# A change to a kernel

A Trainium2 kernel in raw Bass. Each change is traced through the code before it is run; then its result is given, and at the end why.

## The inputs

From the reference program:

~~~python
D_MODEL = 1024
BATCH = 1
SEQ = 1024
DEPTH = 1
N_MIXERS = 2
N_ATTN_LAYERS = (DEPTH + N_MIXERS - 1) // N_MIXERS
N_SSM_LAYERS = DEPTH // N_MIXERS
ATTN_HEAD_DIM = 64
ATTN_HEADS = D_MODEL // ATTN_HEAD_DIM
Q_BLOCK = 128
SSM_EXPAND = 2
SSM_D_INNER = SSM_EXPAND * D_MODEL
SSM_HEAD_DIM = 64
SSM_HEADS = SSM_D_INNER // SSM_HEAD_DIM
SSM_GROUPS = 8
SSM_STATE = 128
SSM_CONV = 4
SSM_CHUNK = 128
SSM_XBC = SSM_D_INNER + 2 * SSM_GROUPS * SSM_STATE
FFN_DIM = 2816
FFN_CONV = 3
PLE_DIM = 256
LN_EPS = 1e-5
RMS_EPS = 1e-5
DEEPNORM_ALPHA = (2 * DEPTH) ** 0.25
DEEPNORM_BETA = (8 * DEPTH) ** -0.25
RET_HEADS = 4
RET_HEAD_DIM = D_MODEL // 2 // RET_HEADS
RET_WIDTH = RET_HEADS * RET_HEAD_DIM
RET_CHUNK = 128
DN_HEADS = 4
DN_HEAD_DIM = D_MODEL // 2 // DN_HEADS
DN_WIDTH = DN_HEADS * DN_HEAD_DIM
DN_CHUNK = 64
CONV_WIDTH = 4
ROPE_THETA = 10000.0
N_GROUPS = 4
EXPERTS_PER_GROUP = 8
N_EXPERTS = N_GROUPS * EXPERTS_PER_GROUP
TOP_K = 2
D_EXPERT = D_MODEL // 2
N_MOD = 6
def setup_inputs(seed=0):
    out = dict(first_inputs(seed))
    for name, value in second_inputs(seed + 1).items():
        if name != "x":
            out[name + "_2"] = value
    return out
def setup_inputs(seed=0):
    import zlib
    import numpy as np
    out = dict(_drawn_inputs(seed))
    spreads = {}
    factors = {'ffn_conv_b': 3.982,
     'ple_b_gate': 8.0,
     'norm1_w_2': 3.395,
     'dn_norm_w_2': 6.807,
     'norm2_w_2': 2.821,
     'b_group_2': 8.701,
     'b_expert_2': 8.0,
     'final_norm_w_2': 26.423}
    for name, (base, spread) in spreads.items():
        noise = np.random.default_rng([zlib.crc32(name.encode()), seed]).standard_normal(out[name].shape)
        drawn = base * np.exp(spread * noise) if base else spread * noise
        out[name] = __import__('jax').numpy.asarray(drawn.astype(out[name].dtype))
    for name, factor in factors.items():
        out[name] = (out[name] * factor).astype(out[name].dtype)
    return out
~~~

## The kernel

This version passes the check below. Parts that the changes do not touch are left out, as marked.

~~~python
import itertools
from contextlib import ExitStack
import numpy as np
import concourse.bass as bass
from concourse import mybir
F32 = mybir.dt.float32
F32R = mybir.dt.float32r
BF16 = mybir.dt.bfloat16
I32 = mybir.dt.int32
U32 = mybir.dt.uint32
ALU = mybir.AluOpType
ACT = mybir.ActivationFunctionType
AX_X = mybir.AxisListType.X
ds = bass.ds
P = 128
T = 1024
D = 1024
TT = T // P
DT = D // P
HALF = 512
NH = D // HALF
# ... lines 22 to 31 left out
MHD = 128
MW = MH * MHD
QKV = 3 * MW // P
N_MOD = 6
GROUPS = 4
PER_GROUP = 8
EXPERTS = GROUPS * PER_GROUP
# ... lines 39 to 50 stand in the diff
FIXED = 3
OTHERS = EXPERTS - FIXED
STRIDE = 18
HT = DE // P
UPS = DT
# ... lines 56 to 62 left out
def group(pe, out, operands):
    last = len(operands) - 1
    for n, (stationary, moving) in enumerate(operands):
        ins = pe.matmul(out, stationary, moving, start=(n == 0), stop=(n == last))
    return ins
def split_group(pe, out, operands, start=True, stop=True):
    last = 3 * len(operands) - 1
# ... lines 70 to 79 left out
def thin_group(pe, out, w, xT, tiles):
    cols, chunk = P // tiles, T // tiles
# ... lines 82 to 90 left out
V_LOW, VT_LOW, Q_HIGH, K_HIGH, V_HIGH, VT_HIGH, Q_LOW, K_LOW = range(8)
GROUP_SIZE = (4, 1, 4, 4, 4, 1, 4, 4)
GROUP_AT = (0,) + tuple(itertools.accumulate(GROUP_SIZE))
# ... lines 94 to 96 left out
def stage_attention(nc, d, m):
    with ExitStack() as ctx:
        def sb(name, shape, dt=F32):
            return ctx.enter_context(nc.sbuf_tensor(name, shape, dt))
# ... lines 101 to 140 left out
        ps = m.ps
# ... lines 142 to 223 left out
        def _(pe):
            def product(s, h, k, bank):
                cols = slice(h * HALF, (h + 1) * HALF)
# ... lines 227 to 230 left out
            def piece(u, n):
                p, g = u // TT, PIECE_GROUP[n]
                part = n - GROUP_AT[g]
# ... lines 234 to 238 left out
                else:
                    of, j, h = (p, -1, int(g == V_HIGH)) if g in (V_LOW, V_HIGH) else qk_of(p, g)
# ... lines 241 to 245 left out
            def scores(u):
# ... lines 247 to 255 left out
                for b in range((width + HALF - 1) // HALF):
                    cols = slice(b * HALF, min(width, (b + 1) * HALF))
# ... lines 258 to 431 left out
        def _(act):
# ... lines 433 to 435 left out
            def fill_copy(u, n):
# ... lines 437 to 446 left out
                else:
                    of, j, h = qk_of(p, g)
# ... lines 449 to 495 left out
            for u in range(UNITS):
                p, t = u // TT, u % TT
                ends = [n for n in pieces(u) if n + 1 in GROUP_AT]
                late = u % TT in (0, 4)
# ... lines 500 to 514 left out
        ins = pe.transpose(ps[:, bank + k // 4, (k % 4) * P:(k % 4 + 1) * P], rows[:, k * P:(k + 1) * P],
                           ident)
# ... lines 517 to 570 left out
def stage_attention_out(nc, d, m):
    with ExitStack() as ctx:
        def sb(name, shape, dt=F32):
            return ctx.enter_context(nc.sbuf_tensor(name, shape, dt))
# ... lines 575 to 581 left out
        x_turned, high_done, low_done = sem("ao_x_turned"), sem("x1_high_done"), sem("x1_low_done")
        spilled = sem("ao_x1_spilled")
        ps = m.ps
# ... lines 585 to 614 left out
        def _(dve):
            def low(t):
# ... lines 617 to 660 left out
def stage_ffn_up(nc, d, m):
    with ExitStack() as ctx:
        def sb(name, shape, dt=F32):
            return ctx.enter_context(nc.sbuf_tensor(name, shape, dt))
# ... lines 665 to 671 left out
        gate = sb("ffn_gate", [P, 2, T])
# ... lines 673 to 676 left out
        ps = m.ps
# ... lines 678 to 715 left out
        def _(act):
            act.wait_ge(taps_loaded, 32)
            with act.Fori(0, FT // 2) as i:
                for s in range(2):
# ... lines 720 to 722 left out
                    act.activation(conv[:, s, :], g_of(s), ACT.Identity, bias=bias[:, ds(c, 1)],
                                   scale=taps[:, ds(c, 1), TAPS - 1]).then_inc(tap2, 1)
                    act.wait_ge(tap0, c + 1)
                    act.wait_ge(gated[s], i)
                    act.activation(gate[:, s, :], conv[:, s, :], ACT.Gelu).then_inc(gelued, 1)
        @block.vector
        def _(dve):
            dve.wait_ge(taps_loaded, 32)
            with dve.Fori(0, FT // 2) as i:
                for s in range(2):
                    c = 2 * i + s
                    dve.wait_ge(tap2, c + 1)
                    dve.scalar_tensor_tensor(conv[:, s, 1:T], g_of(s)[:, 0:T - 1], taps[:, ds(c, 1), 1],
                                             conv[:, s, 1:T], ALU.mult, ALU.add).then_inc(tap1, 1)
                    dve.wait_ge(tap1, c + 1)
                    dve.scalar_tensor_tensor(conv[:, s, 2:T], g_of(s)[:, 0:T - 2], taps[:, ds(c, 1), 0],
# ... lines 739 to 741 left out
                    dve.tensor_tensor(m.hT[:, ds(c, 1), :].rearrange("p c t -> p (c t)"), gate[:, s, :], u_of(s),
                                      ALU.mult).then_inc(gated[s], 1)
# ... lines 744 to 752 stand in the diff
        self.w, self.wp, self.pT, self.bg, self.z, self.c, self.wa, self.nw, self.square = m.ple_tiles
        self.loaded = [sem(f"ple_loaded{n}") for n in range(NH)]
# ... lines 755 to 766 left out
    def load_rows(self, sp):
        sp.dma_start(self.c[:], self.d["c"]).then_inc(self.c_loaded, 16)
        sp.dma_start(self.bg[:], self.d["ple_b_gate"].partition_broadcast(P)).then_inc(self.rows_loaded, 16)
    def load_gate(self, sp, n):
        sp.dma_start(self.w[:, n], self.d["ple_w_gate"][n]).then_inc(self.loaded[n], 16)
    def load_modulation(self, sp):
# ... lines 773 to 775 left out
        sp.dma_start(self.m.mod[0:1, :], self.d["b_ada"].partition_broadcast(1)).then_inc(self.b_loaded, 16)
        for n in range(N_MOD):
            load(0, n)
        sp.dma_start(self.nw[:, 0, :], self.d["norm1_w"].partition_broadcast(P)).then_inc(self.norm_w_loaded, 16)
        sp.dma_start(self.nw[:, 1, :], self.d["norm2_w"].partition_broadcast(P)).then_inc(self.norm_w_loaded, 16)
# ... lines 781 to 786 left out
    def on_tensor(self, pe, turn, turned_out):
        def spread_mod(j):
# ... lines 789 to 791 left out
            pe.matmul(self.ps[:, 6 + j % 2, :], self.m.ones[:], self.m.mod[:, j * HALF:(j + 1) * HALF],
                      start=True, stop=True).then_inc(self.mod_summed, 1)
        for t in range(TT):
            rows = slice(t * P, (t + 1) * P)
            for n in range(NH):
# ... lines 797 to 803 stand in the diff
                elif TT // 2 <= i < TT:
                    turn(i)
                if late == 0:
# ... lines 807 to 811 left out
                elif n == 0:
# ... lines 813 to 815 left out
                group(pe, self.ps[:, b, :], [(self.m.xT[:, k, rows], self.w[:, n, k, :]) for k in range(DT)])
# ... lines 817 to 825 left out
    def on_scalar(self, act, turn_out):
        act.wait_ge(self.c_loaded, 16)
        act.activation(self.c[:], self.c[:], ACT.Silu).then_inc(self.c_silu, 1)
# ... lines 829 to 836 left out
            act.activation(self.square[:], self.m.res[:, t, :], ACT.Square, accum_out=self.m.norm1_ss[:, t:t + 1]
                           ).then_inc(self.squared, 1)
# ... lines 839 to 845 stand in the diff
            act.wait_ge(self.biased, i + 1)
            act.activation(self.z[:, i % 2], self.z[:, i % 2], ACT.Sigmoid).then_inc(self.gated, 1)
            if late >= 0:
                mod_copy(late + 2)
# ... lines 850 to 852 left out
    def on_vector(self, dve):
# ... lines 854 to 870 left out
        for i in range(NH * TT):
            t, n = i // NH, i % NH
            b = 2 * (i % self.SLOTS_PLE)
            cols = slice(n * HALF, (n + 1) * HALF)
# ... lines 875 to 877 left out
                norm_scale(1)
            dve.wait_ge(self.summed, i + 1)
# ... lines 880 to 886 stand in the diff
            dve.tensor_tensor(self.z[:, i % 2], self.z[:, i % 2], self.ps[:, b + 1, :], ALU.mult).then_inc(self.scaled, 1)
            dve.wait_ge(self.scaled, i + 1)
            dve.tensor_tensor(self.m.res[:, t, cols], self.m.res[:, t, cols], self.z[:, i % 2], ALU.add
                              ).then_inc(self.added, 1)
def stage_ffn_down_and_input(nc, d, m):
    with ExitStack() as ctx:
        def sb(name, shape, dt=F32):
            return ctx.enter_context(nc.sbuf_tensor(name, shape, dt))
# ... lines 895 to 906 left out
        x_turned, x_turned_out = sem("x2_turned"), sem("x2_turned_out")
        x1_loaded = sem("down_x1_loaded")
        ps = m.ps
# ... lines 910 to 913 left out
        def feature_read(eng, k):
            eng.wait_ge(h_split[k % 2], PAIRS + k // 2 + 1)
        def over_features(eng, body, between=None):
            pairs = FT // 2
            for half in range(2):
                before = half * pairs
# ... lines 920 to 937 left out
        def _(sp):
            def load(half, s, k, before, first, last):
                if isinstance(before, int) and before == 0:
                    return
                sp.wait_ge(w_split[s], before)
                sp.dma_start(w[:, s], d["ffn_w_down"][at(k)].rearrange("a p n -> p (a n)")
                             ).then_inc(loaded[s], 16)
            sp.dma_start(norm.g[:], d["ln_ffn_g"].partition_broadcast(P)).then_inc(g_loaded, 16)
            sp.dma_start(norm.b[:], d["ln_ffn_b"].partition_broadcast(P)).then_inc(g_loaded, 16)
# ... lines 947 to 964 left out
        def _(act):
            def high(half, s, k, before, first, last):
# ... lines 967 to 992 left out
        def _(pool):
            def low(half, s, k, before, first, last):
# ... lines 995 to 1003 left out
        def _(pe):
            def multiply(half, s, k, before, first, last):
                pe.wait_ge(h_split[s], before + 1)
                pe.wait_ge(w_split[s], before + 1)
                for t in range(BACK):
                    for n in range(NH):
                        if first and half:
                            pe.wait_ge(added, NH * t + n + 1)
                        c, cols = slice(t * P, (t + 1) * P), slice(n * HALF, (n + 1) * HALF)
# ... lines 1013 to 1029 left out
        def _(dve):
            def low(half, s, k, before, first, last):
# ... lines 1032 to 1069 left out
        def sb(name, shape, dt=F32):
            return ctx.enter_context(nc.sbuf_tensor(name, shape, dt))
# ... lines 1072 to 1121 left out
ROW_CHUNKS = 3
def stage_project_rows(nc, d, m):
    with ExitStack() as ctx:
        def sb(name, shape, dt=F32):
            return ctx.enter_context(nc.sbuf_tensor(name, shape, dt))
# ... lines 1127 to 1136 left out
        rows = sb("dn_rows", [P, 2, MH])
# ... lines 1138 to 1151 left out
        ps = m.ps
        shape = [P, TT, MH]
        N = TT * MH
        STEPS = ROW_CHUNKS * DT
# ... lines 1156 to 1186 left out
        def _(pe):
            def tile(s, t):
# ... lines 1189 to 1191 left out
                part = slice(t * P, (t + 1) * P)
# ... lines 1193 to 1356 left out
        def sb(name, shape, dt=F32):
            return ctx.enter_context(nc.sbuf_tensor(name, shape, dt))
# ... lines 1359 to 1362 left out
        tables, kdecay = m.ret_tables, m.ret_kdecay
# ... lines 1364 to 1384 left out
        cols_summed, tap3, tapped, silued = (sem("rc_" + n) for n in (
            "cols_summed", "tap3", "tapped", "silued"))
        squared, picked, rooting, rooted, inverted, stored = (sem("l2_" + n) for n in (
            "squared", "picked", "rooting", "rooted", "inverted", "stored"))
        spread_loaded = [sem("l2_spread_loaded0"), sem("l2_spread_loaded1")]
        normed = sem("l2_normed")
        ps = m.ps
# ... lines 1392 to 1599 left out
def stage_delta(nc, d, m):
    with ExitStack() as ctx:
        def sb(name, shape, dt=F32):
            return ctx.enter_context(nc.sbuf_tensor(name, shape, dt))
# ... lines 1604 to 1627 left out
        masked, y_sum, y_out, w_sum, x_sum, w_done, x_done = (two("dn_" + n) for n in (
            "masked", "y_sum", "y_out", "w_sum", "x_sum", "w_done", "x_done"))
# ... lines 1630 to 1638 left out
        ps = m.ps
# ... lines 1640 to 1642 left out
        PIECES_PER_PAIR = 2 * GATE_CHUNKS * TT // CHUNK_PAIRS
# ... lines 1644 to 1885 left out
        def _(pe):
            def gate_piece(i, n):
                g, part = n // 2 + PIECES_PER_PAIR // 2 * i, n % 2
# ... lines 1889 to 2003 left out
def stage_mix_out_and_norm(nc, d, m):
    with ExitStack() as ctx:
        def sb(name, shape, dt=F32):
            return ctx.enter_context(nc.sbuf_tensor(name, shape, dt))
        def sem(name):
            return nc.alloc_semaphore(name)
        LATE = (TT - 2, TT - 1)
# ... lines 2011 to 2014 left out
        part = sb("mix_part", [P, 2, HALF])
# ... lines 2016 to 2029 left out
        ps = m.ps
# ... lines 2031 to 2114 left out
        def _(dve):
# ... lines 2116 to 2132 left out
            late = m.d_inv[:, LATE[0]:, :]
            dve.wait_ge(squared, 2)
            dve.tensor_scalar(late, late, 1.0 / MHD, EPS, ALU.mult, ALU.add).then_inc(meaned, 1)
            dve.wait_ge(rooted, 1)
            dve.reciprocal(late, late).then_inc(inverted, 1)
# ... lines 2138 to 2144 left out
            for j, t in enumerate(LATE):
                gate = m.mixed[:, t, MW:2 * MW]
# ... lines 2147 to 2149 left out
            for i in range(NH * TT):
                t, n = i // NH, i % NH
                cols = slice(n * HALF, (n + 1) * HALF)
# ... lines 2153 to 2170 left out
def stage_route(nc, d, m):
    with ExitStack() as ctx:
        def sb(name, shape, dt=F32):
            return ctx.enter_context(nc.sbuf_tensor(name, shape, dt))
# ... lines 2175 to 2191 left out
        hot = sb("hot", [P, TOP, TT, EXPERTS])
# ... lines 2193 to 2198 left out
        number, moved, first, own_key, own_blocks, rank, turn, seat = (
            sb("expert_" + n, [EXPERTS, 1]) for n in (
                "number", "moved", "first", "own_key", "own_blocks", "rank", "turn", "seat"))
        seats = sb("expert_seats", [EXPERTS, EXPERTS])
        before = sb("blocks_before", [EXPERTS, EXPERTS])
# ... lines 2204 to 2210 stand in the diff
        token = sb("slot_token_f", [P, STEPS])
        slot_block = sb("slot_block", [P, TOP, TT])
        slot_row = sb("slot_row", [P, TOP, TT])
        at_row = sb("at_row", [P, TOP, TT, P], F32R)
        at_block = sb("at_block", [P, TOP, TT, STEPS], F32R)
# ... lines 2216 to 2221 left out
        seats_ready, seats_summed, before_ready, before_summed, ended_summed, half_ready, half_summed = (
            sem("route_" + n) for n in ("seats_ready", "seats_summed", "before_ready", "before_summed",
                                        "ended_summed", "half_ready", "half_summed"))
        ps = m.ps
        block = ctx.enter_context(nc.Block())
        @block.sync
        def _(sp):
            def load_up(e):
                for n in range(UPS):
# ... lines 2231 to 2233 left out
            def load_down(e):
                for k in range(HT):
                    if e:
                        sp.wait_ge(m.down_loaded[k], 16 * e)
# ... lines 2238 to 2246 stand in the diff
                load_up(e)
                if e == 1:
                    load_down(1)
        @block.tensor
        def _(pe):
            pe.wait_ge(loaded, 80)
            thin_group(pe, ps[:, 0, :], w, m.xT, NH).then_inc(cols_summed, 1)
            pe.wait_ge(cols_out, 1)
            for q in range(HALF // P):
                ins = pe.transpose(ps[:, 4, q * P:(q + 1) * P], log_cols[:, q * P:(q + 1) * P], m.ident[:])
# ... lines 2257 to 2260 left out
            pe.matmul(ps[:, 2, 0:TT * EXPERTS], m.ones[:], flat, start=True, stop=True).then_inc(ranked, 1)
            few = slice(0, EXPERTS)
            pe.wait_ge(seats_ready, 1)
            pe.matmul(ps[:, 5, few], m.ones[few, :], seats[:], start=True, stop=True).then_inc(seats_summed, 1)
            pe.wait_ge(before_ready, 1)
            pe.matmul(ps[:, 6, few], m.ones[few, :], before[:], start=True, stop=True).then_inc(before_summed, 1)
            pe.matmul(ps[:, 7, 0:2 * EXPERTS], m.ones[few, :], by_seat[:].rearrange("p c e -> p (c e)"),
                      start=True, stop=True).then_inc(ended_summed, 1)
            for j in range(TOP):
                pe.wait_ge(blocks_marked, j + 1)
                pe.wait_ge(rows_marked, j + 1)
                for t in range(TT):
                    ins = pe.matmul(ps[:, 3, 0:STEPS], at_row[:, j, t, :], at_block[:, j, t, :],
# ... lines 2274 to 2280 stand in the diff
        @block.scalar
        def _(act):
# ... lines 2283 to 2289 left out
        def _(dve):
            done = 0
            def then(ins):
                nonlocal done
                done += 1
                ins.then_inc(step, 1)
                dve.wait_ge(step, done)
# ... lines 2297 to 2367 left out
            dve.tensor_scalar(seats[:], diagonal, seat[:], None, ALU.mult).then_inc(seats_ready, 1)
# ... lines 2369 to 2386 left out
            for j in range(TOP):
                then(dve.tensor_tensor(at_block[:, j], row(iota[:, 0:STEPS], STEPS), along(slot_block[:, j, :], STEPS),
                                       ALU.is_equal))
                dve.tensor_tensor(at_block[:, j], at_block[:, j], along(ids[:], STEPS), ALU.mult
# ... lines 2391 to 2394 left out
            dve.wait_ge(ended_summed, 1)
            end = ps[:, 7, EXPERTS:2 * EXPERTS]
# ... lines 2397 to 2415 stand in the diff
            return ctx.enter_context(nc.sbuf_tensor(name, shape, dt))
        def sem(name):
            return nc.alloc_semaphore(name)
        ring = sb("moe_ring", [P, COPIES, D])
# ... lines 2420 to 2427 stand in the diff
        raw_up, raw_down, gate2 = m.raw_up, m.raw_down, m.gate2
        up_loaded, down_loaded = m.up_loaded, m.down_loaded
        indexed, up_used, down_used = (sem("moe_" + n) for n in ("indexed", "up_used", "down_used"))
        gathered = m.gathered
# ... lines 2432 to 2443 stand in the diff
            last = eng.value_load(m.last_pair[0:1, 0:1], min_val=STEPS_MIN - 1, max_val=STEPS - 1)
            body(0)
            with eng.Fori(1, last + 1) as i:
                body(i)
            return last
        def earlier(eng, sem, value):
# ... lines 2450 to 2463 stand in the diff
            elif not (isinstance(h, int) and h < 2):
                eng.wait_ge(down_used, 4 * h + n - 11)
        def copy_up(eng, copy, by, h, s, expert, pieces):
            for n in pieces:
                if n in UP_BY[by]:
                    eng.wait_ge(up_loaded[n], 16 * expert + 16)
                    wait_up_slot(eng, h, s, n)
                    copy(ring[:, up_slot(s, n)], raw_up[:, ds(expert % UP_RING, 1), n].rearrange("p a n -> p (a n)")
                         ).then_inc(up_copied[by], 1)
        def copy_down(eng, copy, by, h, s, expert, end=False):
            for k in DOWN_BY[by]:
                eng.wait_ge(down_loaded[k], 16 * expert + 16)
                if end:
                    eng.wait_ge(up_used, 8 * h + k + 5)
                else:
                    eng.wait_ge(up_used, 8 * h + k + 9)
                copy(ring[:, down_slot(s, k)], raw_down[:, ds(expert % DOWN_RING, 1), k].rearrange("p a n -> p (a n)")
                     ).then_inc(down_copied[by], 1)
# ... lines 2482 to 2488 stand in the diff
                    done, value = copied(UP_BY, up_copied, n, last)
                    sp.wait_ge(done, value)
                    sp.wait_ge(up_loaded[n], 16 * seat)
                    sp.dma_start(raw_up[:, seat % UP_RING, n],
                                 d["w13"][ds(expert, 1), :, n].rearrange("a p n -> p (a n)")).then_inc(up_loaded[n], 16)
            def load_down(seat, expert):
                if seat >= DOWN_RING:
                    last = last_of(seat - DOWN_RING)
                for k in range(HT):
                    if seat >= DOWN_RING:
                        done, value = copied(DOWN_BY, down_copied, k, last)
                        sp.wait_ge(done, value)
                    sp.wait_ge(down_loaded[k], 16 * seat)
                    sp.dma_start(raw_down[:, seat % DOWN_RING, k],
                                 d["w2"][ds(expert, 1), :, k].rearrange("a p n -> p (a n)")).then_inc(down_loaded[k], 16)
# ... lines 2504 to 2509 left out
            last = last_of(free)
# ... lines 2511 to 2515 left out
        def _(pool):
            def gather(i, nth):
                pool.tensor_copy(index[:], m.slot_token[:, ds(i, 1)]).then_inc(indexed, 1)
                pool.wait_ge(indexed, nth)
                pool.tensor_tensor(spare[:], m.ident[:, 0:1], m.ident[:, 1:2], ALU.add)
                pool.indirect_dma_start(x[:], None, d["h2_rows"],
                                        bass.IndirectOffsetOnAxis(ap=index[:], axis=0),
                                        bounds_check=T - 1, oob_is_err=False).then_inc(gathered, 16)
            pool.indirect_dma_start(x[:], None, d["h2_rows"],
# ... lines 2525 to 2537 stand in the diff
                pe.wait_ge(gathered, 16 * i + 16)
# ... lines 2539 to 2551 stand in the diff
                pe.wait_ge(hid_out, h + 1)
                pe.wait_ge(y_out, h + 1)
                for k in range(HT):
                    done, value = copied(DOWN_BY, down_copied, k, h)
# ... lines 2556 to 2600 stand in the diff
                act.activation(hidT[:].rearrange("p k n -> p (k n)"), ps[:, 6, 0:HT * ROWS], ACT.Copy
# ... lines 2602 to 2675 stand in the diff
            return ctx.enter_context(nc.sbuf_tensor(name, shape, dt))
        def sem(name):
            return nc.alloc_semaphore(name)
        DEEP = 4
        y = [[sb(f"y{j}{s}", [P, D]) for s in range(DEEP)] for j in range(TOP)]
# ... lines 2681 to 2685 left out
        gathered = [sem(f"fin_gathered{s}") for s in range(DEEP)]
        loaded, first, gated, added, squared, meaned, rooted, inverted, normed, stored = (
# ... lines 2688 to 2691 left out
        def _(pool):
            for t in range(TT):
# ... lines 2694 to 2696 left out
                for j in range(TOP):
                    pool.indirect_dma_start(y[j][s][:], None, d["y_rows"],
                                            bass.IndirectOffsetOnAxis(ap=m.slot[:, j, t:t + 1], axis=0)
                                            ).then_inc(gathered[s], 16)
# ... lines 2701 to 2724 left out
        def _(act):
            def weigh(t):
                act.wait_ge(gathered[t % DEEP], 16 * TOP * (t // DEEP + 1))
# ... lines 2728 to 2741 left out
        def _(sp):
            sp.dma_start(w[:], d["final_norm_w"].partition_broadcast(P)).then_inc(loaded, 16)
            for t in range(TT):
                sp.wait_ge(normed, t + 1)
                sp.dma_start(out[:, t, :], m.res[:, t, :]).then_inc(stored, 16)
            sp.wait_ge(stored, 16 * TT)
# ... lines 2748 to 2750 left out
def retention_tables():
# ... lines 2752 to 2758 left out
    tables = np.stack([decay, qdecay, sdecay]).transpose(2, 0, 1, 3).reshape(P, 3, MW)
# ... lines 2760 to 2771 left out
def build_program(nc, d, out):
    with ExitStack() as ctx:
        m = Memory()
        m.ps = ctx.enter_context(nc.psum_tensor("ps", [P, 8, HALF], F32))
        m.consts = ctx.enter_context(nc.sbuf_tensor("consts", [P, P * len(CONSTS)], F32))
        m.consts_loaded = ctx.enter_context(nc.semaphore("consts_loaded"))
        m.ident, m.ones, m.upto, m.before, m.ahead = (
            m.consts[:, n * P:(n + 1) * P] for n in range(len(CONSTS)))
        def sb(stack, name, shape, dt=F32, side=None):
            return stack.enter_context(nc.sbuf_tensor(name, shape, dt, side=side))
# ... lines 2782 to 2787 left out
def first_block(nc, d, m, sb, ctx):
# ... lines 2789 to 2811 left out
    with ExitStack() as s1:
# ... lines 2813 to 2815 left out
        m.down_loaded = [s1.enter_context(nc.semaphore(f"down_loaded{s}")) for s in range(2)]
# ... lines 2817 to 2821 left out
        m.xT = sb(ctx, "xT", [P, DT, T], F32, "right")
# ... lines 2823 to 2829 left out
def route_tables(m, sb, stack, of=""):
# ... lines 2831 to 2852 left out
def second_block(nc, d, m, sb, out, ctx):
    ahead = ExitStack()
    with ExitStack() as s1:
# ... lines 2856 to 2882 left out
        m.d_inv = sb(s1, "d_inv", [P, TT, MH])
        m.dn_norm_w = sb(s1, "dn_norm_w", [P, MHD])
# ... lines 2885 to 2887 left out
        m.mix_loaded = [s1.enter_context(nc.semaphore(f"mix_loaded{n}")) for n in range(NH)]
        with nc.cleanup_on_exit():
            stage_delta(nc, d, m)
        m.mod = sb(s1, "mod", [P, 3 * D], F32, "right")
        m.route_loaded = ctx.enter_context(nc.semaphore("route_loaded"))
        with nc.cleanup_on_exit():
            stage_mix_out_and_norm(nc, d, m)
# ... lines 2895 to 2909 stand in the diff
        m.up_loaded = [nc.alloc_semaphore(f"moe_up_loaded{n}") for n in range(UPS)]
        m.down_loaded = [nc.alloc_semaphore(f"moe_down_loaded{k}") for k in range(HT)]
# ... lines 2912 to 2936 left out
def kernel(**inputs):
# ... lines 2938 to 2941 left out
    tables, kdecay = retention_tables()
# ... lines 2943 to 2994 left out
    d["y_rows"] = nc.dram_tensor("y_rows", (STEPS * P, D), F32, kind="Internal").ap()
# ... lines 2996 to 2998 left out
    d["mod_row"] = nc.dram_tensor("mod_row", (1, N_MOD * D), F32, kind="Internal").ap()
# ... lines 3000 to 3005 left out
~~~

## The check

Each version is built for the chip and then run in the instruction-level simulator with its race detector on. The run must end, and the outputs must be finite and agree with the reference within bounds. A version can fail by a data race, a semaphore race, a deadlock, NaN or inf, wrong values, a read of memory that it has not written, or a refusal by the build. The simulator fills memory that was never written with NaN and refuses most reads of bytes that still belong to an earlier tile.

## Change 1, to the kernel above

~~~diff
--- before.py
+++ after.py
@@ -39,12 +39,14 @@
 TOP = 2
 DE = 512
 LEVELS = 7
-ROWS = 64
-HALVES = (TOP * T - EXPERTS) // ROWS + EXPERTS
-HALVES += HALVES % 2
-STEPS = HALVES // 2
-STEPS_MIN = EXPERTS // 2
+ROWS = 32
 COPIES = 8
+LANES = P // ROWS
+LANE = 2 * DE // LANES
+PIECES = (TOP * T - EXPERTS) // ROWS + EXPERTS
+PIECES += -PIECES % LANES
+STEPS = PIECES // LANES
+STEPS_MIN = TOP * T // P
 UP_RING = 3
 DOWN_RING = 3
 UNUSED = float(T)
@@ -744,9 +746,9 @@
 class PerLayerInput:
     STEPS = DT * N_MOD
     PER_HALF = 4
-    ADA_HALVES = STEPS // PER_HALF
+    ADA_PIECES = STEPS // PER_HALF
     MOD_CHUNKS = N_MOD * NH
-    PER_LATE_HALF = MOD_CHUNKS // (NH * TT - ADA_HALVES)
+    PER_LATE_HALF = MOD_CHUNKS // (NH * TT - ADA_PIECES)
     SLOTS_PLE = 3
     def __init__(self, d, m, sem):
         self.d, self.m, self.ps = d, m, m.ps
@@ -797,7 +799,7 @@
                 i = NH * t + n
                 b = 2 * (i % self.SLOTS_PLE)
                 cols = slice(n * HALF, (n + 1) * HALF)
-                late = self.PER_LATE_HALF * (i - self.ADA_HALVES)
+                late = self.PER_LATE_HALF * (i - self.ADA_PIECES)
                 if i < 2:
                     turn(2 * i)
                     turn(2 * i + 1)
@@ -839,7 +841,7 @@
         for i in range(NH * TT):
             if TT // 2 <= i < TT:
                 turn_out(i)
-            late = self.PER_LATE_HALF * (i - self.ADA_HALVES)
+            late = self.PER_LATE_HALF * (i - self.ADA_PIECES)
             if late >= 0:
                 mod_copy(late)
                 mod_copy(late + 1)
@@ -880,7 +882,7 @@
             if i >= 2:
                 dve.wait_ge(self.added, i - 1)
             dve.tensor_tensor(self.z[:, i % 2], self.ps[:, b, :], self.bg[:, cols], ALU.add).then_inc(self.biased, 1)
-            if i < self.ADA_HALVES:
+            if i < self.ADA_PIECES:
                 for j in range(self.PER_HALF * i, self.PER_HALF * (i + 1)):
                     ada_product(j)
             dve.wait_ge(self.gated, i + 1)
@@ -2204,7 +2206,7 @@
         by_seat = sb("by_seat", [EXPERTS, 2, EXPERTS])
         ended = sb("seats_ended", [P, EXPERTS])
         half_seat = sb("half_seat", [P, 1])
-        half_seats = sb("half_seats", [P, HALVES])
+        half_seats = sb("half_seats", [P, PIECES])
         row_number = sb("row_number", [P, 1])
         slot_f = sb("slot_f", [P, TOP, TT])
         last_f = sb("last_step_f", [P, 1])
@@ -2238,9 +2240,9 @@
                     sp.dma_start(m.raw_down[:, e, k], d["w2"][e, :, k]).then_inc(m.down_loaded[k], 16)
             load_up(0)
             load_down(0)
-            for h in range(NH):
-                sp.dma_start(m.gate2[h * ROWS:(h + 1) * ROWS, :],
-                             d["mod_row"][0, 5 * D + h * HALF:5 * D + (h + 1) * HALF].partition_broadcast(ROWS)
+            for lane in range(LANES):
+                sp.dma_start(m.gate2[lane * ROWS:(lane + 1) * ROWS, :],
+                             d["mod_row"][0, 5 * D + lane * LANE:5 * D + (lane + 1) * LANE].partition_broadcast(ROWS)
                              ).then_inc(m.gate2_loaded, 16)
             sp.wait_ge(cols_summed, 1)
             for e in range(1, UP_RING):
@@ -2274,7 +2276,7 @@
                                     start=j == 0 and t == 0, stop=j == TOP - 1 and t == TT - 1)
             ins.then_inc(tabled, 1)
             pe.wait_ge(half_ready, 1)
-            pe.matmul(ps[:, 5, 0:HALVES], m.ones[:], half_seats[:], start=True, stop=True).then_inc(half_summed, 1)
+            pe.matmul(ps[:, 5, 0:PIECES], m.ones[:], half_seats[:], start=True, stop=True).then_inc(half_summed, 1)
         @block.gpsimd
         def _(pool):
             pool.memset(m.x_rows[:], 0.0)
@@ -2397,19 +2399,20 @@
             then(dve.tensor_scalar(ended[:], end, row_number[:], None, ALU.is_le))
             then(dve.tensor_reduce(half_seat[:], ended[:], AX_X, ALU.add))
             then(dve.tensor_scalar(half_seat[:], half_seat[:], EXPERTS - 1.0, None, ALU.min))
-            dve.tensor_scalar(half_seats[:], m.ident[:, 0:HALVES], half_seat[:], None, ALU.mult
+            dve.tensor_scalar(half_seats[:], m.ident[:, 0:PIECES], half_seat[:], None, ALU.mult
                               ).then_inc(half_ready, 1)
             dve.tensor_copy(m.seated[:], ps[:, 7, few])
             dve.tensor_scalar(m.last_half[:], end, 1.0, None, ALU.subtract)
-            then(dve.tensor_scalar(last_f[:], end[:, EXPERTS - 1:EXPERTS], 0.5, 0.25 - 1.0, ALU.mult, ALU.add))
+            then(dve.tensor_scalar(last_f[:], end[:, EXPERTS - 1:EXPERTS], 1.0 / LANES, -1.0 / LANES - 0.5 + 0.5 / LANES, ALU.mult, ALU.add))
             then(dve.tensor_scalar(last_f[:], last_f[:], ROUND, ROUND, ALU.add, ALU.subtract))
             dve.tensor_copy(m.last_pair[:], last_f[:])
             dve.wait_ge(tabled, 1)
             then(dve.tensor_scalar(token[:], ps[:, 3, 0:STEPS], UNUSED, None, ALU.add))
             dve.tensor_copy(m.first_index[:], token[:, 0:1])
-            dve.tensor_copy(m.slot_token[:], token[:])
+            dve.memset(m.slot_token[:, STEPS:], T)
+            dve.tensor_copy(m.slot_token[:, 0:STEPS], token[:])
             dve.wait_ge(half_summed, 1)
-            dve.tensor_copy(m.owner[:], ps[:, 5, 0:HALVES])
+            dve.tensor_copy(m.owner[:], ps[:, 5, 0:PIECES])
 def stage_experts(nc, d, m):
     with ExitStack() as ctx:
         def sb(name, shape, dt=F32):
@@ -2420,8 +2423,8 @@
         x = m.x_rows
         xT = sb("moe_xT", [P, DT, P])
         hid_tile = sb("moe_hid", [P, DE])
-        hidT = sb("moe_hidT", [P, HT, ROWS])
-        y = [sb("moe_y0", [P, HALF]), sb("moe_y1", [P, HALF])]
+        hidT = sb("moe_hidT", [P, HT // 2, 2 * ROWS])
+        y = [sb("moe_y0", [P, LANE]), sb("moe_y1", [P, LANE])]
         spare = sb("moe_spare", [P, 1])
         opened = sb("moe_opened", [P, 3])
         index = sb("slot_index", [P, 1], U32)
@@ -2432,12 +2435,15 @@
         stored = [sem("moe_stored0"), sem("moe_stored1")]
         x_turned, x_out, silued, hid_done, hid_turned, hid_out, y_out = (
             sem("moe_" + n) for n in ("x_turned", "x_out", "silued", "hid_done", "hid_turned", "hid_out", "y_out"))
-        UP_BY = {"act": (1, 3, 5), "dve": (0, 2, 4, 6, 7)}
-        DOWN_BY = {"act": (0, 2), "dve": (1, 3)}
+        UP_BY = {"act": (1, 3, 5), "dve": (0, 2, 4, 6), "pool": (7,)}
+        DOWN_BY = {"act": (1,), "dve": (0, 2), "pool": (3,)}
         up_copied = {by: sem("moe_up_copied_" + by) for by in UP_BY}
         down_copied = {by: sem("moe_down_copied_" + by) for by in DOWN_BY}
-        low, high = slice(0, ROWS), slice(ROWS, P)
-        hid = hid_tile[high]
+        low, high = slice(0, P // 2), slice(P // 2, P)
+        lanes = [slice(lane * ROWS, (lane + 1) * ROWS) for lane in range(LANES)]
+        columns = [slice(lane * LANE, (lane + 1) * LANE) for lane in range(LANES)]
+        hid = hid_tile[high, 0:LANE]
+        STORED = 16 * LANES
         ps = m.ps
         block = ctx.enter_context(nc.Block())
         def over_pairs(eng, body):
@@ -2450,14 +2456,20 @@
             if not isinstance(value, int) or value > 0:
                 eng.wait_ge(sem, value)
         def up_slot(s, n):
-            return (HT * s + n) % COPIES
+            return (HT * (s % 2) + n) % COPIES
         def down_slot(s, k):
-            return (HT * (1 - s) + k) % COPIES
+            return (HT * (1 - s % 2) + k) % COPIES
         def copied(tables, sems, piece, h):
-            by = "act" if piece in tables["act"] else "dve"
+            by = next(by for by in tables if piece in tables[by])
             return sems[by], len(tables[by]) * h + tables[by].index(piece) + 1
         def owner_of(eng, h):
             return eng.value_load(m.owner[0:1, ds(h, 1)], min_val=0, max_val=EXPERTS - 1)
+        def owners_of(eng, i):
+            h = LANES * i
+            owners = {s: owner_of(eng, h + s) for s in range(LANES)}
+            if not isinstance(i, int):
+                owners[-1] = owner_of(eng, h - 1)
+            return owners
         def wait_up_slot(eng, h, s, n):
             if n < HT:
                 earlier(eng, up_used, 8 * h + n - 3)
@@ -2482,7 +2494,7 @@
         @block.sync
         def _(sp):
             def last_of(seat):
-                return sp.value_load(m.last_half[0:1, seat:seat + 1], min_val=0, max_val=HALVES - 1)
+                return sp.value_load(m.last_half[0:1, seat:seat + 1], min_val=0, max_val=PIECES - 1)
             def load_up(seat, expert):
                 last = last_of(seat - UP_RING)
                 for n in range(UPS):
@@ -2525,13 +2537,22 @@
                                     bass.IndirectOffsetOnAxis(ap=m.first_index[:], axis=0),
                                     bounds_check=T - 1, oob_is_err=False).then_inc(gathered, 16)
             def step(i):
-                if not isinstance(i, int):
-                    pool.wait_ge(x_turned, i)
-                    gather(i, i)
+                inner = not isinstance(i, int)
+                owners = owners_of(pool, i)
+                for s in range(LANES):
+                    h = LANES * i + s
+                    copy_up(pool, pool.tensor_copy, "pool", h, s, owners[s], range(UPS))
+                    if s == 1:
+                        pool.wait_ge(x_turned, i + 1)
+                        gather(i + 1, i + 1)
+                    if inner or s:
+                        copy_down(pool, pool.tensor_copy, "pool", h - 1, s - 1, owners[s - 1])
             last = over_pairs(pool, step)
-            pool.wait_ge(gathered, 16 * last + 16)
+            h = LANES * last + LANES - 1
+            copy_down(pool, pool.tensor_copy, "pool", h, LANES - 1, owner_of(pool, h), end=True)
+            pool.wait_ge(gathered, 16 * last + 32)
             for s in range(2):
-                pool.wait_ge(stored[s], 32 * last + 48)
+                pool.wait_ge(stored[s], STORED * (LANES // 2) * last + STORED * (LANES // 2) + 16)
         @block.tensor
         def _(pe):
             def turn_x(i):
@@ -2539,13 +2560,13 @@
                 earlier(pe, x_out, i)
                 turn_tile(pe, ps, 0, x[:], m.ident[:]).then_inc(x_turned, 1)
             def multiply_up(h, s):
-                rows = slice(s * ROWS, (s + 1) * ROWS)
+                rows = lanes[s]
                 earlier(pe, hid_done, h - 1)
                 for n in range(UPS):
                     done, value = copied(UP_BY, up_copied, n, h)
                     pe.wait_ge(done, value)
-                    for lane, to in enumerate((low, high)):
-                        ins = pe.matmul(ps[to, 2 + s, :], xT[:, n, rows], ring[:, up_slot(s, n), lane * DE:(lane + 1) * DE],
+                    for to, cols in zip(lanes, columns):
+                        ins = pe.matmul(ps[to, 2 + s % 2, 0:LANE], xT[:, n, rows], ring[:, up_slot(s, n), cols],
                                         start=n == 0, stop=n == UPS - 1)
                     ins.then_inc(up_used, 1)
             def multiply_down(h, s, turned_next=True):
@@ -2556,45 +2577,50 @@
                     pe.wait_ge(done, value)
                     if k == HT - 1 and turned_next:
                         pe.wait_ge(hid_done, h + 2)
-                    for lane, to in enumerate((low, high)):
-                        ins = pe.matmul(ps[to, 4 + s, :], hidT[:, k, :],
-                                        ring[:, down_slot(s, k), lane * HALF:(lane + 1) * HALF],
+                    part = hidT[:, k % 2, k // 2 * ROWS:(k // 2 + 1) * ROWS]
+                    for to, cols in zip(lanes, columns):
+                        ins = pe.matmul(ps[to, 4 + s % 2, 0:LANE], part, ring[:, down_slot(s, k), cols],
                                         start=k == 0, stop=k == HT - 1)
                     ins.then_inc(down_used, 1)
             def turn_hidden():
-                for k in range(HT):
-                    ins = pe.transpose(ps[:, 6, k * ROWS:(k + 1) * ROWS], hid[:, k * P:(k + 1) * P], m.ident[high, high])
+                for k in range(HT // 2):
+                    ins = pe.transpose(ps[:, 6, k * 2 * ROWS:(k + 1) * 2 * ROWS], hid[:, k * P:(k + 1) * P],
+                                       m.ident[high, high])
                 ins.then_inc(hid_turned, 1)
             def step(i):
-                h = 2 * i
+                h = LANES * i
+                inner = not isinstance(i, int)
                 turn_x(i)
-                if not isinstance(i, int):
-                    multiply_down(h - 2, 0)
+                if inner:
+                    multiply_down(h - 2, LANES - 2)
                     turn_hidden()
                 pe.wait_ge(x_out, i + 1)
-                multiply_up(h, 0)
-                if not isinstance(i, int):
-                    multiply_down(h - 1, 1)
-                else:
-                    pe.wait_ge(hid_done, 1)
-                turn_hidden()
-                multiply_up(h + 1, 1)
+                for s in range(LANES):
+                    multiply_up(h + s, s)
+                    if s == LANES - 1:
+                        break
+                    if inner or s:
+                        multiply_down(h + s - 1, s - 1)
+                    else:
+                        pe.wait_ge(hid_done, 1)
+                    turn_hidden()
             last = over_pairs(pe, step)
-            multiply_down(2 * last, 0)
+            h = LANES * last + LANES - 1
+            multiply_down(h - 1, LANES - 2)
             turn_hidden()
-            multiply_down(2 * last + 1, 1, turned_next=False)
+            multiply_down(h, LANES - 1, turned_next=False)
         @block.scalar
         def _(act):
             def copy(out, in_):
                 return act.activation(out, in_, ACT.Copy)
             def turned_x(i):
                 act.wait_ge(x_turned, i + 1)
-                earlier(act, up_used, 16 * i)
+                earlier(act, up_used, 8 * LANES * i)
                 act.activation(xT[:], two_banks(ps, 0), ACT.Copy).then_inc(x_out, 1)
             def gate(h, s):
                 act.wait_ge(up_used, 8 * h + 8)
                 earlier(act, hid_turned, h)
-                act.activation(hid, ps[low, 2 + s, :], ACT.Silu).then_inc(silued, 1)
+                act.activation(hid, ps[low, 2 + s % 2, 0:LANE], ACT.Silu).then_inc(silued, 1)
             def turned_hidden(h):
                 act.wait_ge(hid_turned, h + 1)
                 earlier(act, down_used, 4 * h)
@@ -2602,74 +2628,63 @@
                                ).then_inc(hid_out, 1)
             def store(h, s):
                 act.wait_ge(y_out, h + 3)
-                for lane, of in enumerate((low, high)):
-                    act.dma_start(d["y_rows"][ds(h * ROWS, ROWS), lane * HALF:(lane + 1) * HALF], y[s][of]
-                                  ).then_inc(stored[s], 16)
+                for of, cols in zip(lanes, columns):
+                    act.dma_start(d["y_rows"][ds(h * ROWS, ROWS), cols], y[s % 2][of]).then_inc(stored[s % 2], 16)
             def step(i):
-                h = 2 * i
                 inner = not isinstance(i, int)
-                before = owner_of(act, h - 1) if inner else None
-                now, after = owner_of(act, h), owner_of(act, h + 1)
-                copy_up(act, copy, "act", h, 0, now, range(HT))
-                if inner:
-                    gate(h - 1, 1)
-                turned_x(i)
-                copy_up(act, copy, "act", h, 0, now, range(HT, UPS))
-                if inner:
-                    turned_hidden(h - 1)
-                    store(h - 2, 0)
-                    copy_down(act, copy, "act", h - 1, 1, before)
-                copy_up(act, copy, "act", h + 1, 1, after, range(HT))
-                gate(h, 0)
-                copy_up(act, copy, "act", h + 1, 1, after, range(HT, UPS))
-                turned_hidden(h)
-                if inner:
-                    store(h - 1, 1)
-                copy_down(act, copy, "act", h, 0, now)
+                owners = owners_of(act, i)
+                for s in range(LANES):
+                    h = LANES * i + s
+                    copy_up(act, copy, "act", h, s, owners[s], range(HT))
+                    if inner or s:
+                        gate(h - 1, s - 1)
+                    if s == 0:
+                        turned_x(i)
+                    copy_up(act, copy, "act", h, s, owners[s], range(HT, UPS))
+                    if inner or s:
+                        turned_hidden(h - 1)
+                        if inner or s > 1:
+                            store(h - 2, s - 2)
+                        copy_down(act, copy, "act", h - 1, s - 1, owners[s - 1])
             last = over_pairs(act, step)
-            h = 2 * last + 1
-            gate(h, 1)
+            h, s = LANES * last + LANES - 1, LANES - 1
+            gate(h, s)
             turned_hidden(h)
-            store(h - 1, 0)
-            copy_down(act, copy, "act", h, 1, owner_of(act, h), end=True)
-            store(h, 1)
+            store(h - 1, s - 1)
+            copy_down(act, copy, "act", h, s, owner_of(act, h), end=True)
+            store(h, s)
         @block.vector
         def _(dve):
             def gate(h, s):
                 dve.wait_ge(silued, h + 1)
-                dve.tensor_tensor(hid, hid, ps[high, 2 + s, :], ALU.mult).then_inc(hid_done, 1)
+                dve.tensor_tensor(hid, hid, ps[high, 2 + s % 2, 0:LANE], ALU.mult).then_inc(hid_done, 1)
             def copy_out(h, s):
                 dve.wait_ge(down_used, 4 * h + 4)
-                dve.wait_ge(stored[s], 16 * (h - s) + 16)
-                dve.tensor_tensor(y[s][:], ps[:, 4 + s, :], gate2[:], ALU.mult).then_inc(y_out, 1)
+                dve.wait_ge(stored[s % 2], STORED // 2 * (h - s % 2) + 16)
+                dve.tensor_tensor(y[s % 2][:], ps[:, 4 + s % 2, 0:LANE], gate2[:], ALU.mult).then_inc(y_out, 1)
             def step(i):
-                h = 2 * i
                 inner = not isinstance(i, int)
-                before = owner_of(dve, h - 1) if inner else None
-                now, after = owner_of(dve, h), owner_of(dve, h + 1)
-                copy_up(dve, dve.tensor_copy, "dve", h, 0, now, range(HT))
-                if inner:
-                    gate(h - 1, 1)
-                copy_up(dve, dve.tensor_copy, "dve", h, 0, now, range(HT, UPS))
-                if inner:
-                    copy_out(h - 2, 0)
-                    copy_down(dve, dve.tensor_copy, "dve", h - 1, 1, before)
-                copy_up(dve, dve.tensor_copy, "dve", h + 1, 1, after, range(HT))
-                gate(h, 0)
-                copy_up(dve, dve.tensor_copy, "dve", h + 1, 1, after, range(HT, UPS))
-                if inner:
-                    copy_out(h - 1, 1)
-                copy_down(dve, dve.tensor_copy, "dve", h, 0, now)
+                owners = owners_of(dve, i)
+                for s in range(LANES):
+                    h = LANES * i + s
+                    copy_up(dve, dve.tensor_copy, "dve", h, s, owners[s], range(HT))
+                    if inner or s:
+                        gate(h - 1, s - 1)
+                    copy_up(dve, dve.tensor_copy, "dve", h, s, owners[s], range(HT, UPS))
+                    if inner or s > 1:
+                        copy_out(h - 2, s - 2)
+                    if inner or s:
+                        copy_down(dve, dve.tensor_copy, "dve", h - 1, s - 1, owners[s - 1])
             for s in range(2):
                 dve.memset(opened[:, s:s + 1], 0.0).then_inc(stored[s], 16)
             dve.memset(opened[:, 2:3], 0.0).then_inc(y_out, 2)
-            dve.wait_ge(m.gate2_loaded, 32)
+            dve.wait_ge(m.gate2_loaded, 16 * LANES)
             last = over_pairs(dve, step)
-            h = 2 * last + 1
-            gate(h, 1)
-            copy_out(h - 1, 0)
-            copy_down(dve, dve.tensor_copy, "dve", h, 1, owner_of(dve, h), end=True)
-            copy_out(h, 1)
+            h, s = LANES * last + LANES - 1, LANES - 1
+            gate(h, s)
+            copy_out(h - 1, s - 1)
+            copy_down(dve, dve.tensor_copy, "dve", h, s, owner_of(dve, h), end=True)
+            copy_out(h, s)
 def stage_final(nc, d, m, out):
     with ExitStack() as ctx:
         def sb(name, shape, dt=F32):
@@ -2895,15 +2910,15 @@
     with ExitStack() as s1:
         m.gate = sb(s1, "gate", [P, TOP, TT])
         m.slot = sb(s1, "slot", [P, TOP, TT], U32)
-        m.owner = sb(s1, "owner", [P, HALVES], I32)
+        m.owner = sb(s1, "owner", [P, PIECES], I32)
         m.x_rows = sb(s1, "moe_x", [P, D])
         m.first_index = sb(s1, "first_index", [P, 1], U32)
         m.gathered = nc.alloc_semaphore("moe_gathered")
         m.seated = sb(s1, "seated", [P, EXPERTS], I32)
         m.last_half = sb(s1, "last_half", [P, EXPERTS], I32)
         m.last_pair = sb(s1, "last_pair", [P, 1], I32)
-        m.slot_token = sb(s1, "slot_token", [P, STEPS], U32)
-        m.gate2 = sb(s1, "gate2", [P, HALF])
+        m.slot_token = sb(s1, "slot_token", [P, STEPS + 1], U32)
+        m.gate2 = sb(s1, "gate2", [P, LANE])
         m.gate2_loaded = nc.alloc_semaphore("gate2_loaded")
         sb(s1, "moe_ring_kept", [P, ((UP_RING - 2) * UPS + DOWN_RING * HT) * D], F32, "right")
         m.res_back = [nc.alloc_semaphore(f"res_back{t}") for t in range(TT)]
~~~

### Trace

1. Hunks in order.
 - Constants: ROWS 64 to 32; LANES = 128/32 = 4; LANE = 1024/4 = 256; PIECES = 2016//32 + 32 = 95, rounded to 96; STEPS = 24; STEPS_MIN = 16.
 - PerLayerInput: `ADA_HALVES` renamed `ADA_PIECES`, same value.
 - Route: `half_seats` is [P, 96]; `gate2` is loaded by four DMAs; PSUM bank 5 takes columns 0:96; new `last_f` formula; `slot_token` gains a column, set by memset.
 - Experts tiles: `hidT` [P, 2, 64], `y` [P, 256]; `UP_BY` and `DOWN_BY` gain a "pool" entry.
 - Helpers: `up_slot` and `down_slot` use `s % 2`; `copied` is generalised; `owners_of` is new.
 - Pool: does ring copies and gathers one step ahead.
 - PE: four column lanes in banks 2 to 5; transposes in bank 6.
 - ACT and DVE: steps rewritten over four pieces; `stored` counts 64 per piece.
 - Allocations: `owner`, `slot_token`, `gate2` resized.

2. Counts. Is `last_pair` floor((n-1)/4) for n pieces? The formula gives n/4 - 0.625 before rounding. For n = 64, 15.375 gives 15; n = 65, 15.625 gives 16; n = 68, 16.375 gives 16; n = 95, 23.125 gives 23. The bounds are 15 to 23, matching `STEPS_MIN - 1` and `STEPS - 1`. `m.ident[:, 0:PIECES]` needs 96 of 128 columns. Correct.

3. Gather one ahead. At i = 0 pool waits `x_turned` 1 and calls `gather(1, 1)`, with `indexed` reaching 1. The first gather brings `gathered` to 16 and this one to 32, which `pe.wait_ge(gathered, 16 * i + 16)` wants at i = 1. At last = 23 it reads `slot_token[:, 24]`, which exists and is written by `dve.memset(m.slot_token[:, STEPS:], T)`. Index 1024 exceeds `bounds_check=T - 1` and `oob_is_err=False` applies. The final wait 16*last + 32 matches last + 2 gathers. `index` and `x` are rewritten only after the PE passed the previous gather's full count and turned `x`.

4. Matmul layout. Does splitting into four lanes keep the product? In `multiply_up` partitions 0-31 and 32-63 hold the gate half's columns 0:256 and 256:512; 64-95 and 96-127 hold the other half. `gate` multiplies `ps[low]` with `ps[high]` over 256 columns. `turn_hidden` puts chunk k for the first 32 columns and chunk 2+k for the next 32 into `ps[:, 6, k*64:(k+1)*64]`. `part = hidT[:, k % 2, k // 2 * ROWS:...]` picks chunk 2 for k = 2 at `hidT[:, 0, 32:64]`. Right. The lanes start at 0, 32, 64 and 96, and the Trainium skill (TensorE: Matmul & The Clock Gate) gives those as legal column tiles. Under the PSUM page `first_mm` clears only written quadrants, so four groups in one bank do not clear each other.

5. Stores. Each store adds 4*16 = 64 to `stored[s % 2]` after an initial 16. `copy_out` at h = 2 waits 32*2 + 16 = 80, one prior even store; at h = 3, also 80. At last = 23 the total per parity is 48*64 + 16 = 3088, and the pool formula gives 128*23 + 128 + 16 = 3088. `gate2_loaded` reaches 64, as awaited. These close.

6. Ring order on the PE is up0, up1, down0, up2, down1, up3, down2, up4. Slots: up0 uses 0..7 in order; up1 uses 4..7 then 0..3; down0 uses 4..7; up2 uses 0..7; down1 uses 0..3. For n < 4 the guard is `earlier(eng, up_used, 8 * h + n - 3)`: the prior user is piece n + 4 of h - 1, count 8(h-1) + n + 5 = 8h + n - 3. For n >= 4 and h >= 2 the guard is `down_used` 4h + n - 11, exactly down(h-2) piece n - 4. A middle trip, h = 6, n = 7: slot 7, guard 20, all of down4, which ends in slot 7. Correct.

7. What of h = 1, n >= 4? The guard's second arm is `elif not (isinstance(h, int) and h < 2)`, and `body(0)` passes an int, so there is no wait. Slots 0..3 were filled for up0 pieces 0..3. Does something else order these writes? For act, `UP_BY` is (1, 3, 5): its h = 1 copies of pieces 1 and 3 wait `up_used` 6 and 8, so piece 5 into slot 1 follows up0's piece 1. For dve, pieces 0 and 2 wait 5 and 7, so 4 and 6 (slots 0 and 2) are safe. These two engines inherit the order from their own n < 4 pieces.

8. For pool, `"pool": (7,)` has no n < 4 piece. Its first trip: `copy_up` h = 0, piece 7, to `up_slot(0, 7)` = 7, after `up_loaded[7]`; the h = 0 guard is skipped. Then s = 1: `copy_up` h = 1, piece 7, to `up_slot(1, 7)` = (4 + 7) % 8 = 3. The only wait is `up_loaded[7]` for the owner of piece 1, and the guard is skipped. `wait_ge(x_turned, i + 1)` and the gather come after this copy, and `copy_down` with its `up_used` 12 comes later still.

9. Who else touches slot 3? Act copies up0's piece 3 there (`"act": (1, 3, 5)`), and the PE reads it as `ring[:, up_slot(s, n), cols]` at h = 0, n = 3, which depends on `up_copied["act"]` only. Could `up_loaded[7]` bring an order? Pieces 0 and 1 belong to early seats, whose loads are issued in the route stage before any ring copy, or at most seat 1. Nothing there waits for `up_used` or act's copy. So pool's write of slot 3 is unordered both with act's write and with the PE's read. If it lands early, act overwrites it and up1 reads the wrong piece 7; if in between, up0 reads the wrong weights. Either way it is a write-write and read-write overlap that no semaphore orders.

10. Remaining places. Later trips: pool h >= 2 always waits for `down_used`, so the hole is confined to h = 1. Down copies: k = 3 at h waits `up_used` 8h + 12, so down0 into slot 7 follows up1's piece 3, the last user of slot 7. Deadlock: pool's wait for down(h-2) at h follows its own copy of down(h-2), issued one piece earlier, so no cycle. The down product's `hid_done, h + 2` needs up(h+1), which the PE issues first.

11. PSUM reuse: up h into bank 2 + s % 2 follows `hid_done` h - 1, the gate of h - 2, the same bank. Down h follows `y_out` h + 1, which is copy_out(h - 2). No bank is shared at once.

12. Weighing. Shapes, counts, lanes and store totals all close, and space mostly shrinks. The one fault is pool's first-trip copy of piece 7 at h = 1 into ring slot 3, unordered with act's copy and the PE's read of up0 piece 3. It is missing on every schedule, and it occurs in the first step of the experts stage, before any wrong value could reach an output. The forecast is a data race.

Verdict before the run: it fails with a data race (chance of passing: 5 in 100).

### Result

The version failed with a data race.

~~~text
RaceCondition: Single-core race (core 0)
WRITE(moe_ring) without proper synchronization with prior op WRITE(moe_ring) which is Activation instruction #886, but this WRITE is only synchronized with Activation instructions through #884.
Prior Instruction I-20069 : ACT Activation out=[dt.float32@moe_ring_set+3072:[[8192, 128], [1, 1024]]] in=[dt.float32@moe_raw_up_set:R[Activation_tmp_20067][[24576, 128], [1, 1024]], 0, 1, 0] func=ActivationFunctionType.Copy  update:S[moe_up_copied_act]++1
Current Instruction I-18923 :  PL TensorCopy out=[dt.float32@moe_ring_set+3072:[[8192, 128], [1, 1024]]] in=[dt.float32@moe_raw_up_set:R[Pool_tmp_18932][[24576, 128], [1, 1024]]]  update:S[moe_up_copied_pool]++1
~~~

## Trying a fix

Steps 8 and 9 found it: "moe_ring_set+3072" is ring slot 3. Pool's I-18923 is piece 7 at h = 1, and Activation #886 (I-20069) is piece 3 of up0. `wait_up_slot` must supply `up_used` at least 4 there, which also covers the PE's read.

~~~diff
--- before.py
+++ after.py
@@ -2474,4 +2474,6 @@
             if n < HT:
                 earlier(eng, up_used, 8 * h + n - 3)
+            elif isinstance(h, int) and h == 1:
+                eng.wait_ge(up_used, n - 3)
             elif not (isinstance(h, int) and h < 2):
                 eng.wait_ge(down_used, 4 * h + n - 11)
~~~

Piece n at h = 1 takes the slot of up0's piece n - 4, whose product raises `up_used` to n - 3. For Pool the wait is 4, after Activation's copy and the PE's read. Pool has already copied up0's piece 7, so no cycle forms; ACT and DVE have waited for more by then. Later guards and counts close. The remaining risk is a second fault hidden behind this early stop, for instance in a left-out routing line. Chance of passing: 85 in 100.

The patched version passed the check.

The run confirms that `up_used` at 4 orders Pool's first copy into slot 3, and that no second fault shows in the simulator; the patched version was not run on a chip. The patch cures the fault. It gives up Pool's freedom to make that copy before the PE has used up0's pieces 0 to 3. For ACT and DVE the new waits add no order, and no other printed place needs mending.

## Why change 1 failed

The rule is in the code's other guards: a ring slot may be rewritten only once its last reader has counted. Before the change DVE held piece 7, after its own pieces 0 and 2, and piece 2 at h = 1 had already waited for `up_used` 7.

A chip would be exposed to the same fault: the Trainium skill (Trainium Architecture) says that engines run independently and that unsynchronised access to the same memory is a real hazard.

The trace in hindsight. Steps 7 to 9 decided it, and they hold: step 7 shows that ACT and DVE inherit an order from their n < 4 pieces, step 8 that Pool has none, and step 9 names the slot. Step 9's claim about the loads rests partly on left-out lines of `load_up` in the route stage; the message confirms that they give Pool's copy no order after Activation's copy of piece 3. The patched version keeps the counts of steps 2, 3, 5 and 10, so its pass bears out what they say of `last_pair`, the extra gather, the `stored` totals and deadlock, as far as the simulator goes.

To carry over. When a ring's copies are dealt out to a new engine, recheck each wait that is skipped on the first trips: another engine may have been safe only through its own earlier pieces, and the new engine needs a wait, at that copy or earlier in its own stream, that orders the copy after the slot's last reader.
